# A change to a kernel

A Trainium2 kernel in Tile for eight cores. Each change is traced through the code before it is run; then its result is given, and at the end why.

## The reference

~~~python
import math
import jax, jax.numpy as jnp
from jax import lax
import numpy as np
D_MODEL = 1024
BATCH = 1
SEQ = 512
DEPTH = 1
GRID_W = 64
D_A = D_MODEL
A_BLOCKS = 16
A_BW = D_A // A_BLOCKS
CONV_W = 4
RG_C = 8.0
N_HEADS = 16
HEAD_DIM = 64
D_B = N_HEADS * HEAD_DIM
WIN_R = 8
WIN_C = 16
IN_SPLITS = (D_A, D_A, D_B, D_B, D_B, D_B, D_MODEL, D_MODEL)
IN_COLS = sum(IN_SPLITS)
EPS = 1e-6
kernel_name = "hybrid_rglru_natten_gated_encoder"
def rms_norm(x, g):
    x32 = x.astype(jnp.float32)
    y = x32 * lax.rsqrt(jnp.mean(x32 * x32, axis=-1, keepdims=True) + EPS)
    return (y * g.astype(jnp.float32)).astype(x.dtype)
def block_diag(x, w, b):
    B, S, C = x.shape
    xr = x.reshape(B, S, A_BLOCKS, A_BW)
    return jnp.einsum('bshi,hij->bshj', xr, w).reshape(B, S, C) + b
def centred_dwconv(x, w, b):
    C = x.shape[-1]
    y = lax.conv_general_dilated(
        x, w[:, None, :].astype(x.dtype), window_strides=(1,),
        padding=[(CONV_W // 2, CONV_W - 1 - CONV_W // 2)],
        dimension_numbers=('NWC', 'WIO', 'NWC'), feature_group_count=C)
    return y + b
def _lin_combine(e1, e2):
    a1, b1 = e1
    a2, b2 = e2
    return a1 * a2, a2 * b1 + b2
def rg_lru(x, w_r, b_r, w_i, b_i, lam, reverse):
    x32 = x.astype(jnp.float32)
    r = jax.nn.sigmoid(block_diag(x, w_r, b_r).astype(jnp.float32))
    i = jax.nn.sigmoid(block_diag(x, w_i, b_i).astype(jnp.float32))
    log_a = -RG_C * r * jax.nn.softplus(-lam.astype(jnp.float32))
    a = jnp.exp(log_a)
    u = jnp.sqrt(-jnp.expm1(2.0 * log_a)) * (i * x32)
    _, h = lax.associative_scan(_lin_combine, (a, u), axis=1, reverse=reverse)
    return h
def neighbourhood_attention(q, k, v, rpb):
    B, S, H, dh = q.shape
    rows = S // GRID_W
    win_r = min(WIN_R, rows)
    qg = q.reshape(B, rows, GRID_W, H, dh)
    kg = k.reshape(B, rows, GRID_W, H, dh)
    vg = v.reshape(B, rows, GRID_W, H, dh)
    cols = jnp.arange(GRID_W)
    c0 = jnp.clip(cols - WIN_C // 2, 0, GRID_W - WIN_C)
    cidx = c0[:, None] + jnp.arange(WIN_C)[None, :]
    dcol = cidx - cols[:, None] + (WIN_C - 1)
    scale = dh ** -0.5
    def row_fn(r):
        r0 = jnp.clip(r - win_r // 2, 0, rows - win_r)
        q_r = lax.dynamic_index_in_dim(qg, r, axis=1, keepdims=False)
        k_rows = lax.dynamic_slice_in_dim(kg, r0, win_r, axis=1)
        v_rows = lax.dynamic_slice_in_dim(vg, r0, win_r, axis=1)
        k_win = k_rows[:, :, cidx]
        v_win = v_rows[:, :, cidx]
        s = jnp.einsum('bqhd,bwqkhd->bhqwk', q_r, k_win).astype(jnp.float32) * scale
        drow = r0 + jnp.arange(win_r) - r + (WIN_R - 1)
        bias = rpb[:, drow][:, :, dcol]
        s = s + jnp.transpose(bias, (0, 2, 1, 3)).astype(jnp.float32)[None]
        p = jax.nn.softmax(s.reshape(B, H, GRID_W, win_r * WIN_C), axis=-1)
        p = p.reshape(B, H, GRID_W, win_r, WIN_C).astype(v.dtype)
        return jnp.einsum('bhqwk,bwqkhd->bqhd', p, v_win)
    out = lax.map(row_fn, jnp.arange(rows))
    return jnp.transpose(out, (1, 0, 2, 3, 4)).reshape(B, S, H * dh)
def setup_float32(seed: int = 0) -> dict:
    key = jax.random.key(0)
    ks = jax.random.split(key, 26)
    n = lambda k, shp, s: jax.random.normal(k, shp, jnp.float32) * s
    def lam_init(k):
        a0 = jax.random.uniform(k, (DEPTH, D_A), jnp.float32, 0.9, 0.999)
        u = a0 ** (1.0 / RG_C)
        return jnp.log(u) - jnp.log1p(-u)
    return {
        "x": n(ks[0], (BATCH, SEQ, D_MODEL), 1.0),
        "c": n(ks[1], (BATCH, D_MODEL), 1.0),
        "g_pre": 1.0 + n(ks[2], (DEPTH, D_MODEL), 0.02),
        "w_c": n(ks[3], (DEPTH, D_MODEL, 3 * D_MODEL), D_MODEL ** -0.5),
        "b_c": n(ks[4], (DEPTH, 3 * D_MODEL), 0.02),
        "w_in": n(ks[5], (DEPTH, D_MODEL, IN_COLS), D_MODEL ** -0.5),
        "conv_w": n(ks[6], (DEPTH, CONV_W, D_A), CONV_W ** -0.5),
        "conv_b": n(ks[7], (DEPTH, D_A), 0.02),
        "w_r_f": n(ks[8], (DEPTH, A_BLOCKS, A_BW, A_BW), A_BW ** -0.5),
        "b_r_f": n(ks[9], (DEPTH, D_A), 0.02),
        "w_i_f": n(ks[10], (DEPTH, A_BLOCKS, A_BW, A_BW), A_BW ** -0.5),
        "b_i_f": n(ks[11], (DEPTH, D_A), 0.02),
        "lam_f": lam_init(ks[12]),
        "w_r_b": n(ks[13], (DEPTH, A_BLOCKS, A_BW, A_BW), A_BW ** -0.5),
        "b_r_b": n(ks[14], (DEPTH, D_A), 0.02),
        "w_i_b": n(ks[15], (DEPTH, A_BLOCKS, A_BW, A_BW), A_BW ** -0.5),
        "b_i_b": n(ks[16], (DEPTH, D_A), 0.02),
        "lam_b": lam_init(ks[17]),
        "rpb": n(ks[18], (DEPTH, N_HEADS, 2 * WIN_R - 1, 2 * WIN_C - 1), 0.1),
        "w_pa": n(ks[19], (DEPTH, D_A, D_MODEL), D_A ** -0.5),
        "w_pb": n(ks[20], (DEPTH, D_B, D_MODEL), D_B ** -0.5),
        "w_o": n(ks[21], (DEPTH, D_MODEL, D_MODEL), D_MODEL ** -0.5),
        "g_final": 1.0 + n(ks[22], (D_MODEL,), 0.02),
    }
def reference_float32(x, c, g_pre, w_c, b_c, w_in, conv_w, conv_b, w_r_f, b_r_f, w_i_f, b_i_f, lam_f,
              w_r_b, b_r_b, w_i_b, b_i_b, lam_b, rpb, w_pa, w_pb, w_o, g_final):
    B, S, D = x.shape
    split_pts = list(np.cumsum(IN_SPLITS)[:-1])
    for l in range(DEPTH):
        mod = jax.nn.silu(c) @ w_c[l] + b_c[l]
        shift, scl, gate = jnp.split(mod, 3, axis=-1)
        h = rms_norm(x, g_pre[l]) * (1.0 + scl[:, None, :]) + shift[:, None, :]
        proj = h @ w_in[l]
        xa, za, q, k, v, zb, ga, gb = jnp.split(proj, split_pts, axis=-1)
        xa = centred_dwconv(xa, conv_w[l], conv_b[l])
        h_fwd = rg_lru(xa, w_r_f[l], b_r_f[l], w_i_f[l], b_i_f[l], lam_f[l], reverse=False)
        h_bwd = rg_lru(xa, w_r_b[l], b_r_b[l], w_i_b[l], b_i_b[l], lam_b[l], reverse=True)
        y_a = (h_fwd + h_bwd).astype(x.dtype) * jax.nn.silu(za)
        y_a = y_a @ w_pa[l]
        qh = q.reshape(B, S, N_HEADS, HEAD_DIM)
        kh = k.reshape(B, S, N_HEADS, HEAD_DIM)
        vh = v.reshape(B, S, N_HEADS, HEAD_DIM)
        y_b = neighbourhood_attention(qh, kh, vh, rpb[l]) * jax.nn.silu(zb)
        y_b = y_b @ w_pb[l]
        merged = jax.nn.sigmoid(ga) * y_a + jax.nn.sigmoid(gb) * y_b
        x = x + gate[:, None, :] * (merged @ w_o[l])
    return rms_norm(x, g_final)
_drawn_inputs = setup_float32
def setup_float32(seed=0):
    import zlib
    import numpy as np
    out = dict(_drawn_inputs(seed))
    spreads = {}
    factors = {'g_pre': 3.217,
     'b_r_f': 41.145,
     'b_i_f': 30.907,
     'b_r_b': 44.594,
     'b_i_b': 30.159,
     'rpb': 8.0,
     'g_final': 7.741}
    for name, (base, spread) in spreads.items():
        noise = np.random.default_rng([zlib.crc32(name.encode()), seed]).standard_normal(out[name].shape)
        drawn = base * np.exp(spread * noise) if base else spread * noise
        out[name] = __import__('jax').numpy.asarray(drawn.astype(out[name].dtype))
    for name, factor in factors.items():
        out[name] = (out[name] * factor).astype(out[name].dtype)
    return out
def setup_inputs():
    return {k: jnp.asarray(v).astype(jnp.bfloat16) for k, v in setup_float32(0).items()}
def reference(**inputs):
    out = reference_float32(**{k: v.astype(jnp.float32) for k, v in inputs.items()})
    return jax.tree.map(lambda v: v.astype(jnp.bfloat16), out)
~~~

## The kernel

This version passes the check below.

~~~python
import numpy as np
import concourse.bass as bass
from concourse import mybir
from concourse.libnrt import PhysicalAddress, get_dma_mask_from_physical, logical_to_physical_core_id
BF = mybir.dt.bfloat16
F32 = mybir.dt.float32
ACT = mybir.ActivationFunctionType
ALU = mybir.AluOpType
AX = mybir.AxisListType
GROUPS = [list(range(8))]
NEG = -1e30
def input_shard_spec():
    c8 = ("core_a", "core_b", "hbm")
    return {
        "x": (None, c8, None),
        "w_c": (None, None, c8),
        "b_c": (None, c8),
        "conv_w": (None, None, c8),
        "conv_b": (None, c8),
        "w_r_f": (None, c8, None, None),
        "b_r_f": (None, c8),
        "w_i_f": (None, c8, None, None),
        "b_i_f": (None, c8),
        "lam_f": (None, c8),
        "w_r_b": (None, c8, None, None),
        "b_r_b": (None, c8),
        "w_i_b": (None, c8, None, None),
        "b_i_b": (None, c8),
        "lam_b": (None, c8),
        "rpb": (None, c8, None, None),
    }
def _mask_table():
    m = np.full((128, 3, 32), NEG, np.float32)
    for p in range(128):
        cl = 8 * (p // 64) + 7 - p % 8
        for t, lo in enumerate((max(cl, 8), cl, min(cl, 8))):
            m[p, t, lo : lo + 16] = 0.0
    u = (m.view(np.uint32) >> 16).astype(np.uint16)
    return np.ascontiguousarray(u.reshape(128, 96)).view(np.float32)
def root(arm, q):
    first = arm.logical - arm.logical % 8
    src, dst = (logical_to_physical_core_id(first + i, arm.node_id_4) for i in (q, 0))
    return PhysicalAddress.from_phys(dst, node_id=arm.node_id_4), get_dma_mask_from_physical(src, dst)
def kernel(tc, ins, outs):
    nc = tc.nc
    out = outs[0]
    from contextlib import ExitStack
    with ExitStack() as es:
        P = es.enter_context(tc.sbuf_pool(name="sb", bufs=1))
        ps = es.enter_context(tc.psum_pool(name="ps", bufs=3))
        ps_s = es.enter_context(tc.psum_pool(name="ps_s", bufs=4))
        ps_t = es.enter_context(tc.psum_pool(name="ps_t", bufs=1))
        es.enter_context(tc.manual_schedule())
        def T(shape, dt=F32, name=None):
            return P.tile(shape, dt, name=name)
        def half_bank(*shape, pool=ps_s, tag="S"):
            return pool.tile([128, *shape], BF, name="flip", tag=tag)[:]
        def bank(name, shape=(128, 512)):
            return ps.tile(list(shape), F32, name=name, tag="acc")
        xs = T([64, 1024], BF, "xs")
        nc.sync.dma_start(out=xs[:], in_=ins["x"][0])
        prm = T([8, 128], BF, "prm")
        nc.scalar.dma_start(out=prm[:], in_=ins["c"][0].rearrange("(k p) -> k p", p=128))
        wc = T([128, 8, 384], BF, "wc")
        nc.sync.dma_start(out=wc[:], in_=ins["w_c"][0].rearrange("(k p) n -> p k n", p=128))
        ident = T([128, 128], BF, "ident")
        nc.gpsimd.memset(ident[:], 1.0)
        nc.gpsimd.affine_select(
            out=ident[:], in_=ident[:], pattern=[[-1, 128]], compare_op=ALU.is_equal, fill=0.0,
            base=0, channel_multiplier=1,
        )
        one = T([128, 1], F32, "one")
        nc.vector.memset(one[:], 1.0)
        eps = T([128, 1], F32, "eps")
        nc.vector.memset(eps[:], 1e-6)
        dummy = T([128, 1], F32, "dummy")
        def table(f):
            nc.scalar.activation(dummy[:], one[:], f)
        table(ACT.Sqrt)
        warm = T([128, 512], BF, "warm")
        nc.vector.memset(warm[:], 0.0)
        def warmup(n, cols=512):
            b = bank("warm")
            for i in range(n):
                nc.tensor.matmul(b[:, 0:cols], warm[:, 0:128], warm[:, 0:cols], start=True, stop=True)
        warmup(5)
        pid = nc.sync.partition_id()
        SEC = {"xa": 0, "za": 1, "q": 2, "k": 3, "v": 4, "zb": 5}
        wv = ins["w_in"][0].rearrange("(k p) n -> p k n", p=128)
        w = {s: T([128, 8, 128], BF, f"w_{s}") for s in SEC}
        def load_w(s):
            nc.sync.dma_start(out=w[s][:], in_=wv[:, :, bass.ds(pid * 128 + SEC[s] * 1024, 128)])
        load_w("xa")
        prm2 = T([11, 128], BF, "prm2")
        nc.gpsimd.dma_start(out=prm2[8:11, :], in_=ins["b_c"][0].rearrange("(k p) -> k p", p=128))
        nc.gpsimd.dma_start(out=prm2[0:8, :], in_=ins["g_pre"][0].rearrange("(k p) -> k p", p=128))
        gf_row = T([1, 1024], BF, "gf_row")
        nc.gpsimd.dma_start(out=gf_row[:], in_=ins["g_final"][:].unsqueeze(0))
        prm3 = T([16, 128], BF, "prm3")
        nc.sync.dma_start(out=prm3[0:4, :], in_=ins["conv_w"][0])
        for i, n in enumerate(("conv_b", "b_r_f", "b_i_f", "b_r_b", "b_i_b", "lam_f", "lam_b")):
            (nc.gpsimd if i > 4 else nc.sync).dma_start(out=prm3[4 + i : 5 + i, :], in_=ins[n][:, :])
        ones = T([1, 64], BF, "ones")
        nc.gpsimd.memset(ones[:], 1.0)
        mtab = nc.inline_tensor(_mask_table(), name="mask_tab")
        mask_raw = T([128, 48], F32, "mask")
        mask = mask_raw[:].bitcast(BF).rearrange("p (t w) -> p t w", t=3)
        tb = T([128, 720], BF, "tb")
        nc.vector.memset(tb[:], 0.0)
        bd = T([128, 4, 128], BF, "bd")
        nc.vector.memset(bd[:], 0.0)
        pair = T([128, 128], F32, "pair")
        for i in range(2):
            s = slice(64 * i, 64 * i + 64)
            for j in range(2):
                nc.vector.tensor_copy(pair[s, 64 * j : 64 * j + 64], ident[s, s])
        xta = [T([128, 8, 4, 64], BF, f"xta{i}") for i in range(2)]
        xt = [T([128, 4, 64], BF, f"xt{i}") for i in range(2)]
        moda = T([128, 8, 3], F32, "moda")
        ybr = T([128, 8, 64], BF, "ybr")
        yar = T([128, 8, 64], BF, "yar")
        sgr = T([128, 8, 2, 64], BF, "sgr")
        fa = T([128, 8, 512], BF, "fa")
        cc = es.enter_context(
            tc.collective(replica_groups=GROUPS,
                          shared_outs=[xta[0][:], xta[1][:], moda[:], ybr[:], yar[:], sgr[:], fa[:]], sems=7))
        def gather(i, dst, src):
            inc = cc.remote_dma_broadcast_einops(dst, src, remote_sem=cc.sems[i], repeat="R p f -> S p R f")
            cc.wait_inc(cc.sems[i], inc, acquire=[dst])
        def a2a(i, dst, src):
            inc = cc.remote_dma_broadcast_einops(dst, src, remote_sem=cc.sems[i], rearrange="R p S f -> S p R f")
            cc.wait_inc(cc.sems[i], inc, acquire=[dst])
        junk = T([64, 1024], BF, "junk")
        ssa = T([64, 1], F32, "ssa")
        ssb = T([64, 1], F32, "ssb")
        nc.scalar.activation(junk[:, 0:608], xs[:, 0:608], ACT.Square, accum_out=ssa[:])
        nc.vector.scalar_tensor_tensor(junk[:, 608:1024], xs[:, 608:1024], 1.0 / 1024, xs[:, 608:1024], ALU.mult,
                                       ALU.mult, accum_out=ssb[:])
        nc.vector.tensor_scalar(ssb[:], ssb[:], 1e-6, None, ALU.add)
        pt = half_bank(8)
        nc.tensor.transpose(pt, prm[:], ident[0:8, 0:8])
        warmup(12, 128)
        sd = T([64, 1], F32, "sd")
        nc.scalar.activation(sd[:], ssa[:], ACT.Sqrt, scale=1.0 / 1024, bias=ssb[:])
        pc = T([128, 8], F32, "pc")
        nc.vector.tensor_copy(pc[:], pt)
        hc = T([128, 8], F32, "hc")
        nc.vector.tensor_scalar(hc[:], pc[:], 0.5, None, ALU.mult)
        rstd = T([64, 1], F32, "rstd")
        nc.vector.reciprocal(rstd[:], sd[:])
        xn = T([64, 1024], BF, "xn")
        for i in range(2):
            cs = slice(512 * i, 512 * i + 512)
            nc.vector.tensor_scalar(xn[:, cs], xs[:, cs], rstd[:], None, ALU.mult)
        th_c = T([128, 8], F32, "th_c")
        nc.scalar.activation(th_c[:], pc[:], ACT.Tanh, scale=0.5)
        for i in range(2):
            pxt = half_bank(4, 64)
            for k in range(4):
                c0 = (4 * i + k) * 128
                nc.tensor.transpose(pxt[:, k, :], xn[:, c0 : c0 + 128], ident[0:64, 0:64])
            nc.vector.tensor_copy(xt[i][:], pxt)
        gather(0, xta[0][:].rearrange("p r k f -> p r (k f)"), xt[0][:].rearrange("p k f -> p (k f)"))
        sc = T([128, 8], BF, "sc")
        nc.vector.scalar_tensor_tensor(sc[:], th_c[:], 1.0, hc[:], ALU.add, ALU.mult)
        pt2 = half_bank(16)
        nc.tensor.transpose(pt2[:, 0:11], prm2[:], ident[0:11, 0:11])
        pc2 = T([128, 16], F32, "pc2")
        nc.vector.tensor_copy(pc2[:, 0:11], pt2[:, 0:11])
        pm = bank("pm")
        for j in range(3):
            for k in range(8):
                nc.tensor.matmul(pm[:, j : j + 1], wc[:, k, j * 128 : (j + 1) * 128], sc[:, k : k + 1],
                                 start=(k == 0), stop=(k == 7))
        modl = T([128, 3], F32, "modl")
        nc.vector.tensor_tensor(modl[:], pm[:, 0:3], pc2[:, 8:11], ALU.add)
        gather(2, moda[:], modl[:])
        gather(1, xta[1][:].rearrange("p r k f -> p r (k f)"), xt[1][:].rearrange("p k f -> p (k f)"))
        mod = moda[:].rearrange("p r f -> p (r f)")
        pf = bank("pf")
        for half in range(2):
            nc.tensor.matmul(pf[64 * half : 64 * half + 64, :], ones[:], gf_row[:, 512 * half : 512 * half + 512],
                             start=True, stop=True)
        warmup(14, 256)
        gfin = T([128, 512], BF, "gfin")
        nc.scalar.activation(gfin[:], pf[:], ACT.Identity)
        nc.vector.memset(w["q"][0:1, 0, 0:1], 0.0)
        load_w("q")
        load_w("k")
        wt = T([128, 4, 64], BF, "wt")
        for g, n in enumerate(("w_r_f", "w_r_b", "w_i_f", "w_i_b")):
            nc.sync.dma_start(out=wt[:, g, :], in_=ins[n][0].rearrange("h i j -> (h i) j"))
        load_w("v")
        rp = ins["rpb"][0].rearrange("h a b -> (h a b)")
        for gh in range(2):
            src = bass.AP(rp.tensor, rp.offset, [[31, 8], [1, 8], [1, 706]])
            nc.sync.dma_start(out=tb[64 * gh : 64 * gh + 64, 8 * gh : 8 * gh + 706], in_=src)
        nc.sync.dma_start(out=mask_raw[:], in_=mtab[:, :])
        load_w("zb")
        load_w("za")
        wg = T([128, 8, 256], BF, "wg")
        nc.sync.dma_start(out=wg[:], in_=wv[:, :, bass.ds(pid * 256 + 6144, 256)])
        xr = T([128, 512], BF, "xr")
        nc.sync.dma_start(out=xr[:], in_=ins["x"][0].rearrange("t (h c) -> h t c", h=2))
        wp = {n: T([128, 8, 1024], BF, n) for n in ("w_pa", "w_pb", "w_o")}
        pieces = [(n, k, 2) for n in ("w_pb", "w_pa") for k in (0, 2, 4, 6)] + [("w_o", k, 1) for k in range(8)]
        def load_p(hold=True):
            n, k, c = pieces.pop(0)
            if hold is True:
                nc.vector.memset(wp[n][0:1, k, 0:1], 0.0)
            elif hold:
                nc.vector.tensor_copy(wp[n][0:1, k, 0:1], hold)
            nc.sync.dma_start(out=wp[n][:, k : k + c, :],
                              in_=ins[n][0, 128 * k : 128 * (k + c), :].rearrange("(k p) n -> p k n", p=128))
        for _ in range(10):
            load_p(None)
        G = T([128, 8], F32, "G")
        nc.vector.scalar_tensor_tensor(G[:], mod[:, 8:16], 1.0, pc2[:, 0:8], ALU.add, ALU.mult)
        gcol = T([128, 8], BF, "gcol")
        nc.vector.tensor_copy(gcol[:], mod[:, 16:24])
        pg = bank("pg")
        for j in range(4):
            for half in range(2):
                nc.tensor.matmul(pg[64 * half : 64 * half + 64, j * 128 : (j + 1) * 128],
                                 gcol[:, 4 * half + j : 4 * half + j + 1].to_broadcast([128, 64]), ident[:],
                                 start=True, stop=True)
        ht = [T([128, 512], BF, f"ht{k}") for k in range(8)]
        KO = range(8)
        for i, k in enumerate(KO):
            o = ht[k][:].rearrange("p (r f) -> p r f", f=64)
            src = xta[i // 4][:, :, i % 4, :]
            if i in (2, 6):
                nc.scalar.activation(o, src, ACT.Identity, scale=G[:, k : k + 1], bias=mod[:, k : k + 1])
            else:
                nc.vector.tensor_scalar(o, src, G[:, k : k + 1], mod[:, k : k + 1], ALU.mult, ALU.add)
        def rev(ap):
            return ap.rearrange("p (g r c) -> p r g c", g=8, c=8)[:, ::-1, :, ::-1]
        def nat(ap):
            return ap.rearrange("p (r g c) -> p r g c", g=8, c=8)
        def tok(ap, c0, n):
            return ap.rearrange("p (r c) -> p r c", c=64)[:, :, c0 : c0 + n]
        def proj(name, wt_, mid=None):
            b = bank(f"p_{name}")
            for i, k in enumerate(KO):
                if i == 4 and mid:
                    mid()
                nc.tensor.matmul(b[:], wt_[:, k, :], ht[k][:], start=(i == 0), stop=(i == 7))
            return b
        gate = T([128, 512], F32, "gate")
        nc.scalar.activation(gate[:], pg[:], ACT.Identity)
        pxa = proj("xa", w["xa"])
        pt3 = half_bank(16)
        nc.tensor.transpose(pt3[:, 0:11], prm3[0:11, :], ident[0:11, 0:11])
        pc3 = T([128, 16], F32, "pc3")
        nc.vector.tensor_copy(pc3[:, 0:11], pt3[:, 0:11])
        dg = T([128, 4, 128], BF, "dg")
        for j in range(4):
            nc.vector.tensor_scalar(dg[:, j, :], ident[:], pc3[:, j : j + 1], None, ALU.mult)
        hb = T([128, 4], F32, "hb")
        nc.vector.tensor_scalar(hb[:], pc3[:, 5:9], 0.5, None, ALU.mult)
        lam = pc3[:, 9:11]
        l_abs = T([128, 2], F32, "l_abs")
        nc.vector.tensor_scalar(l_abs[:], lam, -1.0, None, ALU.mult)
        l_m = T([128, 2], F32, "l_m")
        nc.vector.tensor_scalar(l_m[:], l_abs[:], 0.0, None, ALU.max)
        nc.vector.tensor_tensor(l_abs[:], l_abs[:], lam, ALU.min)
        xap = T([128, 515], BF, "xap")
        nc.gpsimd.memset(xap[:, 0:2], 0.0)
        nc.gpsimd.memset(xap[:, 514:515], 0.0)
        nc.scalar.activation(xap[:, 2:514], pxa[:], ACT.Identity)
        l_e = T([128, 2], F32, "l_e")
        nc.scalar.activation(l_e[:], l_abs[:], ACT.Exp)
        l_n = T([128, 2], F32, "l_n")
        nc.scalar.activation(l_n[:], l_e[:], ACT.Ln, bias=1.0)
        sp4 = T([128, 2], F32, "sp4")
        nc.vector.tensor_tensor(sp4[:], l_m[:], l_n[:], ALU.add)
        nc.vector.tensor_scalar(sp4[:], sp4[:], 4.0, None, ALU.mult)
        qt = T([128, 512], BF, "qt")
        b = proj("q", w["q"])
        nc.scalar.activation(rev(qt[:]), nat(b[:]), ACT.Identity, scale=0.125)
        table(ACT.Exp)
        nc.vector.tensor_copy(bd[0:64, :, 0:64], wt[0:64, :, :])
        nc.vector.tensor_copy(bd[64:128, :, 64:128], wt[64:128, :, :])
        bc = bank("conv")
        for j in range(4):
            nc.tensor.matmul(bc[:], dg[:, j, :], xap[:, j : j + 512], start=(j == 0), stop=(j == 3))
        xc = T([128, 512], BF, "xc")
        nc.vector.tensor_scalar(xc[:], bc[:], pc3[:, 4:5], None, ALU.add)
        bm = T([128, 2, 2, 512], BF, "bm")
        nc.gpsimd.memset(bm[:, :, 0, 64:128], NEG)
        nc.gpsimd.memset(bm[:, :, 1, 384:448], NEG)
        def bias(pr, col, t, w0, n):
            tv = tb[:, 0:1]
            src = bass.AP(tv.tensor, tv.offset + w0, [list(tv.ap[0]), [465, 2], [31, 8], [1, n]])
            nc.vector.tensor_tensor(
                out=bm[:, :, pr, col : col + 8 * n].rearrange("p h (r w) -> p h r w", w=n),
                in0=src,
                in1=mask[:, t, w0 : w0 + n].unsqueeze(1).unsqueeze(1).to_broadcast([128, 2, 8, n]),
                op=ALU.add,
            )
        kt = T([128, 512], BF, "kt")
        pk = proj("k", w["k"])
        bias(0, 0, 0, 8, 8)
        bias(0, 128, 0, 16, 16)
        bias(0, 256, 1, 0, 16)
        bias(0, 384, 1, 16, 16)
        nc.vector.tensor_copy(kt[:], pk[:])
        bias(1, 0, 1, 0, 16)
        bias(1, 128, 1, 16, 16)
        bias(1, 256, 2, 0, 16)
        bias(1, 448, 2, 16, 8)
        tg = T([128, 4, 512], F32, "tg")
        HB = (0, 2, 1, 3)
        a = T([128, 2, 512], F32, "a")
        a2 = T([128, 2, 512], F32, "a2")
        th = T([128, 2, 512], F32, "th")
        z = T([128, 2, 512], F32, "z")
        m = T([128, 2, 512], BF, "m")
        zq = T([128, 2, 512], BF, "zq")
        u = T([128, 2, 512], BF, "u")
        hs = T([128, 2, 512], BF, "hs")
        y = T([128, 2, 512], F32, "y")
        for g in range(4):
            b = bank(f"g{g}") if g < 2 else ps_s.tile([128, 512], F32, name=f"g{g}", tag="S")
            nc.tensor.matmul(b[:], bd[:, g, :], xc[:], start=True, stop=True)
            nc.scalar.activation(tg[:, g, :], b[:], ACT.Tanh, scale=0.5, bias=hb[:, HB[g] : HB[g] + 1])
            if g < 2:
                nc.gpsimd.tensor_scalar(y[:, g, :], tg[:, g, :], 1.0, sp4[:, g : g + 1], ALU.add, ALU.mult)
        for d in range(2):
            nc.gpsimd.tensor_scalar(tg[:, 2 + d, :], tg[:, 2 + d, :], 1.0, 1.0, ALU.add, ALU.mult)
            nc.scalar.activation(a[:, d, :], y[:, d, :], ACT.Exp, scale=-1.0)
            nc.gpsimd.tensor_tensor(a2[:, d, :], a[:, d, :], a[:, d, :], ALU.mult)
            nc.scalar.activation(th[:, d, :], y[:, d, :], ACT.Tanh)
        for d in range(2):
            nc.gpsimd.tensor_tensor(m[:, d, :], tg[:, 2 + d, :], xc[:], ALU.mult)
        vs = T([128, 4, 128], BF, "vs")
        vT = T([128, 4, 128], BF, "vT")
        b = proj("v", w["v"])
        nc.vector.tensor_copy(vT[:, 0:3, :].rearrange("p t (r c) -> p r t c", c=16),
                              tok(b[:], 8, 48).rearrange("p r (t c) -> p r t c", c=16))
        nc.vector.tensor_copy(vT[:, 3, :].rearrange("p (g r c) -> p r g c", g=2, c=8), nat(b[:])[:, :, 0:8:7, :])
        VT = ((3, 0), (0, 1), (1, 2), (2, 3))
        mx = T([128, 2, 4], F32, "mx")
        rs = T([128, 2, 4], F32, "rs")
        rr = T([128, 2, 4], F32, "rr")
        pe = T([128, 2, 4, 256], BF, "pe")
        pn = T([128, 2, 4, 256], BF, "pn")
        ptT = T([128, 2, 4, 2, 128], BF, "ptT")
        def scores(pr):
            S = []
            for h in range(2):
                S.append(ps_s.tile([128, 2, 256], F32, name="S", tag="S"))
                nc.tensor.matmul(S[h][:].rearrange("p a b -> p (a b)"), ident[:], bm[:, h, pr, :], start=True, stop=True,
                                 skip_group_check=True)
            for i in range(2):
                blk = 2 * pr + i
                if blk == 0:
                    segs = ((0, 0, 8), (128, 8, 16))
                elif blk == 3:
                    segs = ((0, 40, 16), (192, 56, 8))
                else:
                    segs = ((0, 16 * blk - 8, 16), (128, 16 * blk + 8, 16))
                for col, c0, n in segs:
                    for h in range(2):
                        hs_ = slice(64 * h, 64 * h + 64)
                        nc.tensor.matmul(S[h][:, i, col : col + 8 * n], qt[hs_, 128 * blk : 128 * blk + 128],
                                         tok(kt[hs_, :], c0, n), start=False, stop=True, skip_group_check=True)
            return S
        def rowmax(S, pr, h):
            nc.vector.tensor_reduce(mx[:, h, 2 * pr : 2 * pr + 2], S[h][:], AX.X, ALU.max, negate=True)
        def expo(S, pr, h):
            for i in range(2):
                blk = 2 * pr + i
                nc.scalar.activation(pe[:, h, blk, :], S[h][:, i, :], ACT.Exp, bias=mx[:, h, blk : blk + 1],
                                     accum_out=rs[:, h, blk : blk + 1])
        def norm(pr, h):
            bs = slice(2 * pr, 2 * pr + 2)
            nc.vector.reciprocal(rr[:, h, bs], rs[:, h, bs])
            for i in range(2):
                blk = 2 * pr + i
                nc.vector.tensor_scalar(pn[:, h, blk, :], pe[:, h, blk, :], rr[:, h, blk : blk + 1], None, ALU.mult)
        def flip(pr, h):
            pT = half_bank(4, 128, pool=ps_t, tag="t") if h == 0 else half_bank(4, 128)
            for i in range(2):
                for t in range(2):
                    nc.tensor.transpose(pT[:, 2 * i + t, :], pn[:, h, 2 * pr + i, 128 * t : 128 * t + 128], ident[:])
            o = ptT[:, h, 2 * pr : 2 * pr + 2, :, :].rearrange("p a b q -> p (a b) q")
            nc.vector.tensor_copy(o, pT)
        def weigh(pr):
            for i in range(2):
                blk = 2 * pr + i
                for t in range(2):
                    for h in range(2):
                        hs_ = slice(64 * h, 64 * h + 64)
                        nc.tensor.matmul(ot[hs_, blk * 128 : (blk + 1) * 128], vs[:, VT[blk][t], hs_],
                                         ptT[:, h, blk, t, :], start=(t == 0), stop=(t == 1))
        def silu(s, b):
            o = T([128, 512], BF, f"s_{s}")
            nc.scalar.activation(o[:], b[:], ACT.Silu)
            return o
        def zstep(d):
            nc.vector.scalar_tensor_tensor(z[:, d, :], a2[:, d, :], 1.0, th[:, d, :], ALU.add, ALU.mult)
        S0 = scores(0)
        S1 = scores(1)
        pv = half_bank(4, 128, pool=ps_t, tag="t")
        for t in range(4):
            nc.tensor.transpose(pv[:, t, :], vT[:, t, :], ident[:])
        rowmax(S0, 0, 0)
        rowmax(S0, 0, 1)
        rowmax(S1, 1, 0)
        rowmax(S1, 1, 1)
        expo(S0, 0, 0)
        expo(S0, 0, 1)
        expo(S1, 1, 0)
        expo(S1, 1, 1)
        ot = ps_s.tile([128, 512], F32, name="ot", tag="S")
        pzb = proj("zb", w["zb"])
        nc.vector.tensor_copy(vs[:], pv)
        zstep(0)
        norm(0, 0)
        norm(0, 1)
        zstep(1)
        norm(1, 0)
        norm(1, 1)
        nc.scalar.activation(zq[:], z[:], ACT.Sqrt, scale=0.25)
        table(ACT.Silu)
        pza = proj("za", w["za"])
        flip(0, 0)
        flip(0, 1)
        nc.vector.tensor_tensor(u[:, 0, :], zq[:, 0, :], m[:, 0, :], ALU.mult)
        nc.vector.tensor_tensor_scan(hs[:, 0, :], a[:, 0, :], u[:, 0, :], 0.0, ALU.mult, ALU.add)
        szb = silu("zb", pzb)
        sza = silu("za", pza)
        sg = T([128, 8, 2, 64], BF, "sg")
        tgg = y
        def mid():
            weigh(0)
            flip(1, 0)
            flip(1, 1)
        def sig(j):
            nc.gpsimd.tensor_scalar(sg[:, :, j, :], tgg[:, j, :].rearrange("p (s f) -> p s f", f=64), 0.5, 0.5,
                                    ALU.mult, ALU.add)
        pg0 = proj("g_0", wg[:, :, 0:128], mid)
        weigh(1)
        nc.scalar.activation(tgg[:, 0, :], pg0[:], ACT.Tanh, scale=0.5)
        nc.vector.tensor_tensor(u[:, 1, :], zq[:, 1, :], m[:, 1, :], ALU.mult)
        nc.vector.tensor_tensor_scan(hs[:, 1, ::-1], a[:, 1, ::-1], u[:, 1, ::-1], 0.0, ALU.mult, ALU.add)
        load_p()
        load_p()
        yb = T([128, 512], BF, "yb")
        nc.vector.tensor_tensor(nat(yb[:]), rev(ot[:]), nat(szb[:]), ALU.mult)
        a2a(3, ybr[:], yb[:].rearrange("p (s f) -> p s f", f=64))
        sig(0)
        hsum = T([128, 512], BF, "hsum")
        nc.vector.tensor_tensor(hsum[:], hs[:, 0, :], hs[:, 1, :], ALU.add)
        ya = T([128, 512], BF, "ya")
        nc.vector.tensor_tensor(ya[:], hsum[:], sza[:], ALU.mult)
        a2a(4, yar[:], ya[:].rearrange("p (s f) -> p s f", f=64))
        load_p()
        load_p()
        pg1 = proj("g_1", wg[:, :, 128:256])
        nc.scalar.activation(tgg[:, 1, :], pg1[:], ACT.Tanh, scale=0.5)
        sig(1)
        a2a(5, sgr[:].rearrange("p r j f -> p r (j f)"), sg[:].rearrange("p r j f -> p r (j f)"))
        load_p(sg[0:1, 7, 1, 0:1])
        load_p(sg[0:1, 7, 1, 0:1])
        table(ACT.Sqrt)
        mT = T([128, 8, 64], BF, "mT")
        t1 = T([128, 8, 64], F32, "t1")
        t2 = T([128, 8, 64], F32, "t2")
        for src, wn, tt in ((ybr, "w_pb", t2), (yar, "w_pa", t1)):
            for hf in range(2):
                pp = bank("pp", (128, 4, 64))
                for mm in range(4):
                    for k in range(8):
                        c0 = (4 * hf + mm) * 128
                        nc.tensor.matmul(pp[:, mm, :], wp[wn][:, k, c0 : c0 + 128], src[:, k, :],
                                         start=(k == 0), stop=(k == 7))
                ms = slice(4 * hf, 4 * hf + 4)
                r0 = (4 if tt is t2 else 0) + 2 * hf
                nc.vector.tensor_tensor(tt[:, ms, :], pp[:], sgr[:, r0 : r0 + 2, :, :].rearrange("p r j f -> p (r j) f"),
                                        ALU.mult)
                if tt is t1:
                    nc.vector.tensor_tensor(mT[:, ms, :], t1[:, ms, :], t2[:, ms, :], ALU.add)
        pO = bank("pO")
        for k in range(8):
            for half in range(2):
                nc.tensor.matmul(pO[64 * half : 64 * half + 64, :], mT[:, k, :], wp["w_o"][:, k, 512 * half : 512 * half + 512],
                                 start=(k == 0), stop=(k == 7))
        y1 = T([128, 512], F32, "y1")
        nc.vector.tensor_tensor(y1[:], pO[:], gate[:], ALU.mult)
        y2 = T([128, 512], F32, "y2")
        nc.vector.tensor_tensor(y2[:], y1[:], xr[:], ALU.add)
        ssf = T([128, 1], F32, "ssf")
        junk2 = T([128, 512], BF, "junk2")
        nc.scalar.activation(junk2[:], y2[:], ACT.Square, accum_out=ssf[:])
        pss = bank("pss")
        nc.tensor.matmul(pss[:, 0:1], pair[:], ssf[:], start=True, stop=True)
        sf = T([128, 1], F32, "sf")
        nc.scalar.activation(sf[:], pss[:, 0:1], ACT.Sqrt, scale=1.0 / 1024, bias=eps[:])
        rf = T([128, 1], F32, "rf")
        nc.vector.reciprocal(rf[:], sf[:])
        fin = T([128, 512], BF, "fin")
        nc.vector.scalar_tensor_tensor(fin[:], y2[:], rf[:], gfin[:], ALU.mult, ALU.mult)
        for arm in tc.SwitchCoreId([mybir.EngineType.Pool, mybir.EngineType.SP, mybir.EngineType.Activation], n=512):
            r = arm.logical % 8
            to0 = [root(arm, q) for q in range(8)]
            cc.remote_dma(fa[:, r, :], fin[:], remote_sem=cc.sems[6], pid=to0[r][0].pnc, routing_id=to0[r][0].rid,
                          dma_engine_mask=to0[r][1])
            if r == 0:
                cc.wait_inc(cc.sems[6], sum(x[1].bit_count() for x in to0), acquire=[fa[:]])
                for half in range(2):
                    s = slice(64 * half, 64 * half + 64)
                    c = slice(512 * half, 512 * half + 512)
                    (nc.sync, nc.scalar)[half].dma_start(out=out[0, :, c].rearrange("(r t) j -> t r j", t=64),
                                                         in_=fa[s, :, :])
~~~

## The check

Each version is built for the chip and then run in the instruction-level simulator with its race detector on. The run must end, and the outputs must be finite and agree with the reference within bounds. A version can fail by a data race, a semaphore race, a deadlock, NaN or inf, wrong values, a read of memory that it has not written, or a refusal by the build. The simulator fills memory that was never written with NaN and refuses most reads of bytes that still belong to an earlier tile. Tile gives a tile its slot at its first write; tiles of one tag take their slots in the order in which the code first writes them, while other ready work may be reordered; a deadlock over slots is found when the kernel is built.

## Change 1, to the kernel above

~~~diff
--- before.py
+++ after.py
@@ -120,10 +120,10 @@
         ybr = T([128, 8, 64], BF, "ybr")
         yar = T([128, 8, 64], BF, "yar")
         sgr = T([128, 8, 2, 64], BF, "sgr")
-        fa = T([128, 8, 512], BF, "fa")
+        fa = [T([128, 8, 256], BF, f"fa{i}") for i in range(2)]
         cc = es.enter_context(
             tc.collective(replica_groups=GROUPS,
-                          shared_outs=[xta[0][:], xta[1][:], moda[:], ybr[:], yar[:], sgr[:], fa[:]], sems=7))
+                          shared_outs=[xta[0][:], xta[1][:], moda[:], ybr[:], yar[:], sgr[:], fa[0][:], fa[1][:]], sems=8))
         def gather(i, dst, src):
             inc = cc.remote_dma_broadcast_einops(dst, src, remote_sem=cc.sems[i], repeat="R p f -> S p R f")
             cc.wait_inc(cc.sems[i], inc, acquire=[dst])
@@ -500,17 +500,21 @@
         nc.scalar.activation(sf[:], pss[:, 0:1], ACT.Sqrt, scale=1.0 / 1024, bias=eps[:])
         rf = T([128, 1], F32, "rf")
         nc.vector.reciprocal(rf[:], sf[:])
-        fin = T([128, 512], BF, "fin")
-        nc.vector.scalar_tensor_tensor(fin[:], y2[:], rf[:], gfin[:], ALU.mult, ALU.mult)
+        fin = [T([128, 256], BF, f"fin{i}") for i in range(2)]
+        for i in range(2):
+            c = slice(256 * i, 256 * i + 256)
+            nc.vector.scalar_tensor_tensor(fin[i][:], y2[:, c], rf[:], gfin[:, c], ALU.mult, ALU.mult)
         for arm in tc.SwitchCoreId([mybir.EngineType.Pool, mybir.EngineType.SP, mybir.EngineType.Activation], n=512):
             r = arm.logical % 8
             to0 = [root(arm, q) for q in range(8)]
-            cc.remote_dma(fa[:, r, :], fin[:], remote_sem=cc.sems[6], pid=to0[r][0].pnc, routing_id=to0[r][0].rid,
-                          dma_engine_mask=to0[r][1])
+            for i in range(2):
+                cc.remote_dma(fa[i][:, r, :], fin[i][:], remote_sem=cc.sems[6 + i], pid=to0[r][0].pnc,
+                              routing_id=to0[r][0].rid, dma_engine_mask=to0[r][1])
             if r == 0:
-                cc.wait_inc(cc.sems[6], sum(x[1].bit_count() for x in to0), acquire=[fa[:]])
-                for half in range(2):
-                    s = slice(64 * half, 64 * half + 64)
-                    c = slice(512 * half, 512 * half + 512)
-                    (nc.sync, nc.scalar)[half].dma_start(out=out[0, :, c].rearrange("(r t) j -> t r j", t=64),
-                                                         in_=fa[s, :, :])
+                for i in range(2):
+                    cc.wait_inc(cc.sems[6 + i], sum(x[1].bit_count() for x in to0), acquire=[fa[i][:]])
+                    for half in range(2):
+                        s = slice(64 * half, 64 * half + 64)
+                        c = slice(512 * half + 256 * i, 512 * half + 256 * i + 256)
+                        (nc.sync, nc.scalar)[half].dma_start(out=out[0, :, c].rearrange("(r t) j -> t r j", t=64),
+                                                             in_=fa[i][s, :, :])
~~~

### Trace

1. The diff in order.
 - Hunk 1: `fa`, one [128, 8, 512] BF tile, becomes the list `fa[0]`, `fa[1]` of [128, 8, 256] BF tiles. `shared_outs` names both, and `sems=7` becomes `sems=8`.
 - Hunk 2a: `fin` [128, 512] becomes two [128, 256] tiles, filled by two `scalar_tensor_tensor` instructions over column slices of `y2` and `gfin`.
 - Hunk 2b: one `cc.remote_dma` per core becomes two, on `cc.sems[6]` and `cc.sems[7]`.
 - Hunk 2c: core 0 runs two `wait_inc`, each followed by two output DMAs, where it ran one and two. No PSUM bank or pool tag is touched.

2. Tiles and space. The old `fa` took 8*512*2 = 8192 bytes per partition; the two new ones take 2 * 8*256*2 = 8192. The old `fin` took 1024 bytes; the new ones take 2 * 512. Growth is zero. The default-tag question: does `P.tile` in a list make both entries share one slot of the `bufs=1` pool? `T` passes a `name`, and the names are `fa0`, `fa1`, `fin0`, `fin1`, all distinct. The same helper makes `xta0`, `xta1`, which are both alive at once in the code before. No slot is contended.

3. Stale names. Does any line still use `fa` or `fin` as a single tile? The uses of `fa` are `shared_outs`, the remote write, the `acquire` and the output `in_`; all four are rewritten with an index. `fin` appears only in the two lines of hunk 2. The new `c = slice(...)` at function level shadows nothing needed: `load_p` has its own local `c`, and `ins["c"]` is a string key. Inside the arm `r` is set before use, and the loop variable `i` is not needed by `root(arm, q)`. This holds.

4. The final vector work, by hand.
 - i=0: `fin[0][:]` = `y2[:, 0:256]` * `rf[:]` * `gfin[:, 0:256]`.
 - i=1: the same with columns 256:512 into `fin[1]`.
 Operands are SBUF with 128 partitions starting at 0, and `rf` is a [128, 1] F32 scalar as before. The two SBUF tensor inputs start in the same quadrant, so the hang condition in the Trainium skill's VectorE page is not met. `y2`, `rf` and `gfin` are wholly written earlier: `y2` by a full-width add, `gfin` by an activation over `pf[:]`. The union of the two outputs is all of the old `fin`, element for element. Values agree.

5. Remote writes. Does each core fill the right bytes? Core r sends `fin[0]` to `fa[0][:, r, :]` and `fin[1]` to `fa[1][:, r, :]`, shape [128, 256] on both sides.
 - r=0: block 0 of each tile.
 - r=3: block 3.
 - r=7: block 7, the last.
 The destinations are disjoint over r and over i. The source of each DMA is its own tile, so its RAW dependency is on one vector instruction, tracked by Tile. `fin[i]` is never rewritten, so no WAR arises while the transfer is in flight. On core 0, blocks 0 to 7 of both tiles are written, so the later reads find no unwritten bytes.

6. Semaphores. Can a wait be met by the wrong increments? The Trainium skill's DMA page warns that two DMAs in flight sharing one semaphore can satisfy a count before one has landed. Here i=0 increments `cc.sems[6]` and i=1 increments `cc.sems[7]`. Indices 0 to 5 belong to the two gathers of `xta`, `moda` and the three `a2a` calls; 6 and 7 are otherwise unused, and `sems=8` makes index 7 exist. Had both transfers used one semaphore, early engine increments of i=1 could have stood in for i=0; the separate index closes that.

7. Count. The expected value was `sum(x[1].bit_count() for x in to0)` for one DMA per source core with the mask `to0[r][1]`. Each semaphore now still gets exactly one DMA per source core with that same mask. Halving the columns does not touch the mask `to0[r][1]` passed as `dma_engine_mask`. The sum over eight cores, core 0 included, is the value waited for, on each semaphore separately.

8. Order on core 0. Could the first wait block something the second needs? The `remote_dma` loop is complete, both i, before `if r == 0`. So core 0 issues both of its own sends first, and the other seven cores never wait here. Both counts therefore arrive whatever order the transfers finish in. If the i=1 data lands first, `wait_inc` on 6 merely holds, then `wait_inc` on 7 passes at once. No cycle forms.

9. Acquire and reads. `wait_inc(cc.sems[6 + i], ..., acquire=[fa[i][:]])` comes before both output DMAs of that i, and each reads only `fa[i]`. For i=0 the reads touch `fa[0]` while remote writes may still land in `fa[1]`; these are different tiles, so bytes never overlap. With a single `fa` and a column split the acquire would have covered mixed bytes; the split tile avoids it.

10. Output addresses. Partition 64*half + t holds token t, columns 512*half onward.
 - i=0, half=0: columns 0:256.
 - i=0, half=1: 512:768.
 - i=1, half=0: 256:512.
 - i=1, half=1: 768:1024.
 Four disjoint ranges cover 1024. Shapes: `out[0, :, c]` is [512, 256], rearranged to [64, 8, 256]; `fa[i][s, :, :]` is [64, 8, 256]. Row r*64 + t matches core r's tokens, since `x` is sharded 64 tokens per core. Dim 0 of the SBUF side is partitions with one-row step. Contiguous runs are 256*2 = 512 bytes, legal.

11. Queues. SP and ACT each issue two output DMAs in place of one, into disjoint DRAM columns, so their mutual completion order does not matter. `SwitchCoreId` still names Pool, SP and Activation, the engines in use; `n=512` is unchanged. What the collective does with its semaphores at exit is not in the printed lines, and 8 is below the 256 on the core, of which some are reserved.

12. Weighing. No fault was met. The riskiest new access is the read of `fa[1]` by the i=1 output DMAs, closed by `cc.wait_inc(cc.sems[6 + i], ..., acquire=[fa[i][:]])` on a semaphore only those transfers increment. The forecast is that the version passes.

Verdict before the run: it passes the check (chance of passing: 92 in 100).

### Result

The version passed the check.

## Why change 1 passed

A near version gave wrong values:

~~~text
AssertionError: relative error 7.095885e-01 > 2e-2
assert 0.7095884685511873 < 0.02
~~~

From that version to this one:

~~~diff
--- before.py
+++ after.py
@@ -121,8 +121,8 @@
         yar = T([128, 8, 64], BF, "yar")
         sgr = T([128, 8, 2, 64], BF, "sgr")
-        fa = T([128, 8, 512], BF, "fa")
+        fa = [T([128, 8, 256], BF, f"fa{i}") for i in range(2)]
         cc = es.enter_context(
             tc.collective(replica_groups=GROUPS,
-                          shared_outs=[xta[0][:], xta[1][:], moda[:], ybr[:], yar[:], sgr[:], fa[:]], sems=7))
+                          shared_outs=[xta[0][:], xta[1][:], moda[:], ybr[:], yar[:], sgr[:], fa[0][:], fa[1][:]], sems=8))
         def gather(i, dst, src):
             inc = cc.remote_dma_broadcast_einops(dst, src, remote_sem=cc.sems[i], repeat="R p f -> S p R f")
@@ -501,16 +501,20 @@
         rf = T([128, 1], F32, "rf")
         nc.vector.reciprocal(rf[:], sf[:])
-        fin = T([128, 512], BF, "fin")
-        nc.vector.scalar_tensor_tensor(fin[:], y2[:], rf[:], gfin[:], ALU.mult, ALU.mult)
+        fin = [T([128, 256], BF, f"fin{i}") for i in range(2)]
+        for i in range(2):
+            c = slice(256 * i, 256 * i + 256)
+            nc.vector.scalar_tensor_tensor(fin[i][:], y2[:, c], rf[:], gfin[:, c], ALU.mult, ALU.mult)
         for arm in tc.SwitchCoreId([mybir.EngineType.Pool, mybir.EngineType.SP, mybir.EngineType.Activation], n=512):
             r = arm.logical % 8
             to0 = [root(arm, q) for q in range(8)]
-            cc.remote_dma(fa[:, r, 0:256], fin[:, 0:256], remote_sem=cc.sems[6], pid=to0[r][0].pnc, routing_id=to0[r][0].rid,
-                          dma_engine_mask=to0[r][1])
+            for i in range(2):
+                cc.remote_dma(fa[i][:, r, :], fin[i][:], remote_sem=cc.sems[6 + i], pid=to0[r][0].pnc,
+                              routing_id=to0[r][0].rid, dma_engine_mask=to0[r][1])
             if r == 0:
-                cc.wait_inc(cc.sems[6], sum(x[1].bit_count() for x in to0), acquire=[fa[:, :, 0:256]])
-                for half in range(2):
-                    s = slice(64 * half, 64 * half + 64)
-                    c = slice(512 * half, 512 * half + 256)
-                    (nc.sync, nc.scalar)[half].dma_start(out=out[0, :, c].rearrange("(r t) j -> t r j", t=64),
-                                                         in_=fa[s, :, 0:256])
+                for i in range(2):
+                    cc.wait_inc(cc.sems[6 + i], sum(x[1].bit_count() for x in to0), acquire=[fa[i][:]])
+                    for half in range(2):
+                        s = slice(64 * half, 64 * half + 64)
+                        c = slice(512 * half + 256 * i, 512 * half + 256 * i + 256)
+                        (nc.sync, nc.scalar)[half].dma_start(out=out[0, :, c].rearrange("(r t) j -> t r j", t=64),
+                                                             in_=fa[i][s, :, :])
~~~

The split could most easily have broken at coverage: two half-width transfers must together carry all 512 columns of each core's result, and core 0 must store both. The loop `cc.remote_dma(fa[i][:, r, :], fin[i][:], remote_sem=cc.sems[6 + i]` sends both halves, and `c = slice(512 * half + 256 * i, 512 * half + 256 * i + 256)` stores 0:256, 512:768, 256:512 and 768:1024, all 1024 columns of `out`.

The near version has the lines for the first half only: `fa[:, r, 0:256], fin[:, 0:256]` and `c = slice(512 * half, 512 * half + 256)`. It stores 0:256 and 512:768, so 512 of 1024 columns are never written by the kernel. The relative error 7.095885e-01 is close to sqrt(1/2), about 0.707, the error of an output that has lost half of its energy. The message does not name the columns, but the two diffs together show that the near version departs from the passing kernel at the top only in these column slices, in the transfer, the `acquire` and the stores.

Order holds because each half has its own semaphore and its own buffer. By default `wait_inc` executes nothing by itself; core 0's later reads of `fa[i]`, named in `acquire=[fa[i][:]]`, wait for the count of `cc.sems[6 + i]`.

On a chip. No chip run of this version is shown, and a pass in the simulator leaves that open.

The trace in hindsight. The forecast was right. Step 10 decided it, with four ranges covering 1024 columns; steps 5 to 7 and 9 close arrival. Step 8 is false: "`wait_inc` on 6 merely holds, then `wait_inc` on 7 passes at once". The call holds no engine; later reads of `fa[0]` wait for semaphore 6 and later reads of `fa[1]` for semaphore 7. Its conclusion, no cycle, stands, since no core's send depends on either count. Step 7's total rests on `remote_dma` adding one per mask bit, which the printed lines do not define; the passing run settles that doubt for half-width transfers. Step 11 left the collective's exit to unprinted lines; announced counts are waited for at kernel end. Step 3 miscounts: `fin` stands in three statements, its allocation, the vector instruction and the `cc.remote_dma`, and all three are rewritten, so its conclusion stands. Step 9 goes too far in saying that a single `fa` with a column split would have mixed bytes in the acquire: the near version's `acquire=[fa[:, :, 0:256]]` names one half of a single tile.

To carry over. When a transfer to a root core is split by columns, add up the column ranges sent and the ranges stored against the full width, and check that each part that is waited for separately has its own semaphore, and that an `acquire` names the buffer its stores read.
